# Two-layer hybrid SSM, convolution, feed-forward and mixture-of-experts backbone

A Trainium2 kernel in raw Bass, and a series of changes to it. Each change is traced through the code, then its result is given.

The kernel keeps a transposed activation `hT` on chip and runs two layers, each with an SSM branch and a convolution branch, followed by a dense feed-forward block in layer 0 and a mixture of experts at the end. Each engine has its own instruction stream: the tensor engine multiplies and transposes into the eight banks of `ps`, the Scalar and Vector engines evacuate and combine those banks, and DMAs stream weights into the `ring` slots. `work` is one large buffer in which many views, such as `T1`, `X`, `Fq` and `acc`, share columns at different times. The experts run in a hardware loop over `e` with eleven steps each, and a second phase runs when an expert receives more than 128 tokens. Every order between engines comes from counted semaphores, and `link` chains dependent Vector instructions.

## The inputs

The reference program's inputs, by name, type and shape:

~~~text
x: float32 [1, 256, 1024]
c: float32 [1, 1024]
ctx: float32 [1, 256, 1024]
c_ctx: float32 [1024]
w_ada: float32 [2, 1024, 6144]
b_ada: float32 [2, 6144]
g_pre_mix: float32 [2, 1024]
g_post_mix: float32 [2, 1024]
g_pre_ffn: float32 [2, 1024]
g_post_ffn: float32 [2, 1024]
w_in: float32 [2, 1024, 1536]
ssm_lam_re: float32 [2, 2, 32, 64]
ssm_lam_im: float32 [2, 2, 32, 64]
ssm_log_dt: float32 [2, 2, 32]
ssm_b_re: float32 [2, 2, 32, 64, 16]
ssm_b_im: float32 [2, 2, 32, 64, 16]
ssm_c_re: float32 [2, 2, 32, 16, 64]
ssm_c_im: float32 [2, 2, 32, 16, 64]
ssm_d: float32 [2, 512]
ssm_w_glu: float32 [2, 512, 512]
ssm_b_glu: float32 [2, 512]
conv_w: float32 [2, 31, 512]
conv_b: float32 [2, 512]
conv_ln_g: float32 [2, 512]
conv_ln_b: float32 [2, 512]
w_out: float32 [2, 1024, 1024]
ffn_w_gate: float32 [1, 1024, 2816]
ffn_w_up: float32 [1, 1024, 2816]
ffn_w_down: float32 [1, 2816, 1024]
moe_w_router: float32 [1, 1024, 8]
moe_b_router: float32 [1, 8]
moe_w_gate: float32 [1, 8, 1024, 2816]
moe_w_up: float32 [1, 8, 1024, 2816]
moe_w_down: float32 [1, 8, 2816, 1024]
~~~

## The kernel

This version passes the check below. Parts that the changes do not touch are left out, as marked.

~~~python
from contextlib import ExitStack
import concourse.bass as bass
from concourse import mybir
ALU = mybir.AluOpType
ACT = mybir.ActivationFunctionType
AX_X = mybir.AxisListType.X
F32 = mybir.dt.float32
I32 = mybir.dt.int32
U32 = mybir.dt.uint32
P = 128
HP = 64
TWO_PI = 6.283185307179586
PI = 3.1415925
ROUND = 12582912.0
TWO_PI_HI = 6.28125
TWO_PI_MID = 0.0019350051879882812
TWO_PI_LO = 3.0199159819e-07
UNROUTED = 1024.0
def hybrid_backbone(nc, x, c, ctx_in, c_ctx, w_ada, b_ada, g_pre_mix, g_post_mix, g_pre_ffn, g_post_ffn, w_in,
                    lam_re, lam_im, log_dt, b_re, b_im, c_re, c_im, ssm_d, w_glu, b_glu, conv_w, conv_b,
                    ln_g, ln_b, w_out, ffn_gate, ffn_up, ffn_down, router_w, router_b, moe_gate, moe_up,
                    moe_down, out):
    _, S, D = x.shape
    T = 2 * S
    L = w_ada.shape[0]
    KC = D // P
    DS = ssm_d.shape[1]
    MC = DS // P
    G, NS, GH = b_re.shape[2:]
    Q = G // 2
    HQ = Q // 2
    CL = P // GH
    NJ = T // CL
    NB = 8
    CW = conv_w.shape[1]
    PAD = CW // 2
    FF = ffn_gate.shape[2]
    FN = FF // P
    NM = w_ada.shape[2] // P
    NE = router_w.shape[2]
    FE = moe_gate.shape[3]
    EPS = 1e-6
    LAT = slice(S, T)
    ALL = slice(0, T)
    assert (S, D, L, DS, G, NS, GH, FN) == (256, 1024, 2, 512, 32, 64, 16, 22) and FE == FF
    with ExitStack() as stack:
        sems = {}
        def sem(name):
            if name not in sems:
                sems[name] = stack.enter_context(nc.semaphore(name))
            return sems[name]
        def sb(name, shape, dt=F32):
            return stack.enter_context(nc.sbuf_tensor(name, shape, dt))
        hT = sb("hT", [P, KC, T])
        aT = sb("aT", [P, KC, T])
        SLOT = KC * 512
        ring = sb("ring", [P, 4 * SLOT])
        WORK = 18944
        work = sb("work", [P, WORK])
        apad = sb("apad", [P, MC, 2, S + 2 * PAD])
        ps = stack.enter_context(nc.psum_tensor("ps", [P, 8, 512], F32))
        def view(start, dims, names, rest="", **kw):
            size = 1
            for d in dims:
                size *= d
            return work[:, start:start + size].rearrange(f"p ({names}) -> p {names}", **dict(zip(names.split(), dims)))
        E = view(0, [2, 2, HQ, (CL + 1) * GH], "d r q x")
        Wst = view(4608, [2, 2, HQ, P], "d r q x")
        K = view(8704, [2, 2, 4, P], "f a q x")
        Fq = view(10752, [2, 2, 4, P], "d r q x")
        Pst = view(10752, [2, 2, HQ, NJ], "d r q j")
        R = view(12800, [2, 2, 4, P], "d a q x")
        yt = view(12800, [CL, 256], "t x")
        X = view(14848, [2, 2, HQ, NJ], "d r q j")
        T1 = view(14848, [G, 4, GH], "g i h")
        U = view(16896, [G, NJ], "g j")
        GO = view(16896, [MC, T], "m t")
# ... lines 78 to 83 left out
        rows_w = work[0:L * CW, 13568:14080]
        rows_d = work[0:G, 14080:14336].rearrange("p (l s h) -> p l s h", l=L, s=CL)
        load_d = work[0:G, 14336:14368].rearrange("p (l h) -> p l h", l=L)
        load_dt = work[0:64, 14368:14370]
        dt = work[0:64, 14370:14372]
        zl = work[:, 4608:4864].rearrange("p (k x) -> p k x", k=4)
        dz = work[:, 4864:5760].rearrange("p (k x) -> p k x", k=14)
        hid = view(0, [FN, T], "f t")
        xg = view(0, [NE, KC, P], "e k s")
        Gt = view(8192, [NE, S], "e t")
        acc = view(10240, [KC, S], "k t")
        ysb = view(12288, [D], "n")
        ident = sb("ident", [P, P])
        ones = sb("ones", [P, P])
        iota_s = sb("iota_s", [P, P])
        before = sb("before", [P, P])
        eyeh = sb("eyeh", [P, GH])
        eps_t = sb("eps_t", [P, 1])
        vT = sb("vT", [P, 112])
        bT = sb("bT", [P, L * NM])
        cwT = sb("cwT", [P, MC, L * CW])
        dT = sb("dT", [P, L, G])
        spare = ring[:, 3 * SLOT:4 * SLOT]
        pw = spare[:, 0:1152].rearrange("p (r l d q s) -> p r l d q s", r=2, l=L, d=2, q=Q)
        aw = sb("aw", [P, 2, L, 2, Q, NB])
        pc = sb("pc", [P, 4, 64])
# ... lines 110 to 142 left out
        def slot(n):
            return ring[:, (n % 3) * SLOT:(n % 3 + 1) * SLOT]
        def cols(w, a, b, at=0):
            return at, w.shape[0] // P, b - a, w[:, a:b].rearrange("(k p) n -> p k n", p=P)
        ADA = NM // 4
        steps = [[cols(w_ada[l], 512 * i, 512 * i + 512)] for l in range(L) for i in range(ADA)]
        N_ADA = len(steps)
# ... lines 150 to 168 left out
        def weights(n, i=0):
            a, k, w, _ = steps[n][i]
            return slot(n)[:, a:a + k * w].rearrange("p (k w) -> p k w", k=k)
        def norm_cols(n):
            return LAT if n > 4 else ALL
        def streams(cs):
            return [(1, LAT)] if cs == LAT else [(0, slice(0, S)), (1, LAT)]
        GU = [ring[:, 4096 * i:4096 * (i + 1)].rearrange("p (a k f) -> p a k f", a=2, k=KC) for i in range(4)]
        DN = [None] * 3
# ... lines 178 to 185 left out
        NSTEP = FE // 256
        USES = [3, 3, 3, 2]
        DUSES = [4, 4, 3]
        block = stack.enter_context(nc.Block())
        @block.sync
        def _(sp):
            def load(n):
                if n >= 3:
                    sp.wait_ge(sem("step_used"), n - 2)
                for i, (_, _, _, src) in enumerate(steps[n]):
                    sp.dma_start(weights(n, i), src).then_inc(sem(f"ring_in{n % 3}"), 16)
# ... lines 197 to 208 left out
            def load_gu(e, c):
                for i, w in enumerate((moe_gate, moe_up)):
                    sp.dma_start(GU[c % 4][:, i], w[0, e, :, 256 * c:256 * c + 256].rearrange("(k p) n -> p k n", p=P))\
                        .then_inc(sem(f"gu_in{c % 4}"), 16)
            def load_dn(e, c):
                sp.dma_start(DN[c % 3], moe_down[0, e, 256 * c:256 * c + 256, :].rearrange("(f p) n -> p f n", p=P))\
                    .then_inc(sem(f"dn_in{c % 3}"), 16)
            def experts(ph):
                g0 = ph * NE * NSTEP
                if ph:
                    sp.wait_ge(sem("dn_done"), g0)
                else:
                    sp.wait_ge(sem("step_used"), len(steps))
                for c in range(4):
                    load_gu(0, c)
                sp.wait_ge(sem("moved"), 20 * (ph + 1))
                for c in range(3):
                    load_dn(0, c)
                def body(e, last):
                    for c in range(NSTEP):
                        if c + 4 < NSTEP or not last:
                            after = c if c + 4 < NSTEP else (8, 9, 10, 7)[c + 4 - NSTEP]
                            sp.wait_ge(sem("gu_done"), e * NSTEP + (g0 + after + 1))
                            load_gu(e if c + 4 < NSTEP else e + 1, (c + 4) % NSTEP)
                        if c >= 1 and (c + 2 < NSTEP or not last):
                            after = c - 1 if c + 2 < NSTEP else (9, 10)[c + 2 - NSTEP]
                            sp.wait_ge(sem("dn_done"), e * NSTEP + (g0 + after + 1))
                            load_dn(e if c + 2 < NSTEP else e + 1, (c + 2) % NSTEP)
                    if not last:
                        load_dn(e + 1, 2)
                with sp.Fori(0, NE - 1) as e:
                    body(e, False)
                body(NE - 1, True)
# ... lines 242 to 276 left out
        def _(act):
# ... lines 278 to 318 left out
            def prep(l, h):
                for qq in range(2):
                    n = 4 * l + 2 * h + qq
                    for i in range(4):
                        act.wait_ge(sem("w_turned"), 4 * n + i + 1)
                        act.activation(Wst[:, i // 2, i % 2, 4 * qq:4 * qq + 4, :],
                                       ps[:, i, :].rearrange("p (q x) -> p q x", q=4), ACT.Copy).then_inc(sem("w_copied"), 1)
                    for i in range(4):
                        d, r_ = i // 2, i % 2
                        b = Bb[:, r_, d, HQ * h + 4 * qq:HQ * h + 4 * qq + 4, :].rearrange("p q (s h) -> p q s h", s=1)
                        act.activation(Fq[:, d, r_].rearrange("p q (s h) -> p q s h", h=GH), b.broadcast_to([P, 4, CL, GH]),
                                       ACT.Copy).then_inc(sem("b_spread"), 1)
                    act.wait_ge(sem("r_ready"), n + 1)
                    if 2 * l + h:
                        act.wait_ge(sem("y_chunks"), 4 * (2 * l + h))
                    for s in range(CL):
                        row = slice(GH * s, GH * s + GH)
                        act.dma_start(K[row, qq, :, :, GH * s:P].rearrange("p a q x -> p (a q) x"),
                                      R[row, 0, :, :, 0:P - GH * s].rearrange("p a q x -> p (a q) x")).then_inc(sem("k_in"), 16)
                        if s:
                            act.dma_start(K[row, qq, :, :, 0:GH * s].rearrange("p a q x -> p (a q) x"),
                                          R[row, 1, :, :, P - GH - GH * s:P - GH].rearrange("p a q x -> p (a q) x")).then_inc(sem("k_in"), 16)
            def norm(n, src, ready):
                cs = norm_cols(n)
                for k in range(KC):
                    i = KC * n + k
                    ready(k)
                    if i >= 2:
                        act.wait_ge(sem("sq_used"), i - 1)
                    act.activation(sq[:, i % 2, cs], src(k), ACT.Square).then_inc(sem("sq_ready"), 1)
                act.wait_ge(sem("sq_used"), KC * n + KC)
                act.activation(std[:, cs], ps[:, 6, cs], ACT.Sqrt, bias=eps_t[:, 0:1], scale=1.0 / D)\
                    .then_inc(sem("std_ready"), 1)
            def shift(n):
                l, i = n // 4, 3 * (n % 4 // 2)
                for k in range(KC):
                    for j, (s, cols_) in enumerate(streams(norm_cols(n))):
                        act.wait_ge(sem(f"scaled{n}"), k * len(streams(norm_cols(n))) + j + 1)
                        act.activation(aT[:, k, cols_], aT[:, k, cols_], ACT.Identity,
                                       bias=modT[:, l, KC * i + k, s:s + 1]).then_inc(sem(f"a_ready{n}"), 1)
            prep(0, 0)
            for l in range(L):
                lat = LAT if l else ALL
                n0 = 4 * l
                norm(n0, lambda k: hT[:, k, norm_cols(n0)],
                     (lambda k: None) if l == 0 else (lambda k: act.wait_ge(sem("h_ready3"), k + 1)))
                shift(n0)
                for i in range(4):
                    act.wait_ge(sem(f"u_done{l}"), i + 1)
                    act.activation(T1[:, :, i, :], ps[:, i, :].rearrange("p (g h) -> p g h", h=GH), ACT.Copy).then_inc(sem(f"t1_copied{l}"), 1)
                for m in range(MC):
                    act.wait_ge(sem(f"vg_done{l}"), m + 1)
                    if m >= 2:
                        act.wait_ge(sem(f"gated{l}"), m - 1)
                    act.activation(sg[:, m % 2, lat], ps[:, 5 + 2 * (m % 2), lat], ACT.Sigmoid).then_inc(sem(f"vg_sig{l}"), 1)
                for h in range(2):
                    if 2 * l + h:
# ... lines 376 to 383 left out
                    for m in (2 * h, 2 * h + 1):
                        act.wait_ge(sem(f"conv_done{l}"), m + 1) if m % 2 == 0 else None
                        if m % 2 == 0:
                            act.activation(aT[:, MC + m, lat], ps[:, 7, lat], ACT.Identity,
                                           bias=vT[:, 72 + MC * l + m:73 + MC * l + m]).then_inc(sem(f"conv_copied{l}"), 1)
                    for i in range(4):
                        act.wait_ge(sem("y_chunks"), 4 * (2 * l + h) + i + 1)
# ... lines 391 to 394 left out
                    for i in range(2):
                        act.wait_ge(sem("z_turned"), 2 * (2 * l + h) + i + 1)
                        act.activation(aT[:, 2 * h + i, :].rearrange("p (j t) -> p j t", t=CL),
                                       ps[:, 4 + i, :].rearrange("p (t j) -> p j t", t=CL), ACT.Gelu_apprx_tanh)\
                            .then_inc(sem(f"z_ready{l}"), 1)
                    m = 2 * h + 1
                    act.wait_ge(sem(f"conv_done{l}"), m + 1)
                    act.activation(aT[:, MC + m, lat], ps[:, 7, lat], ACT.Identity,
                                   bias=vT[:, 72 + MC * l + m:73 + MC * l + m]).then_inc(sem(f"conv_copied{l}"), 1)
                for m in range(MC):
                    act.wait_ge(sem(f"glu_done{l}"), m + 1)
# ... lines 406 to 425 left out
                if l == 0:
                    for i in range(FN):
                        act.wait_ge(sem("ffn_done"), i + 1)
                        if i >= 2:
                            act.wait_ge(sem("hid_ready"), i - 1)
                        act.activation(sg[:, i % 2, :], ps[:, 2 * (i % 3), :], ACT.Silu).then_inc(sem("ffn_silu"), 1)
                    norm(3, lambda k: aT[:, k, :], lambda k: act.wait_ge(sem("y_copied3"), k + 1))
            act.wait_ge(sem("top2"), 1)
            act.activation(gw[:, :, 1:2], gw[:, :, 0:1], ACT.Exp).then_inc(sem("gate_exp"), 1)
            def experts(ph):
                for i in range(16):
                    act.wait_ge(sem("gathered"), 16 * ph + i + 1)
                    act.activation(xg[:, 4 * (i % 2):4 * (i % 2) + 4, i // 2, :],
                                   ps[:, i % 4, :].rearrange("p (e s) -> p e s", e=4), ACT.Copy).then_inc(sem("moved"), 1)
                for i in range(4):
                    act.wait_ge(sem("gates_turned"), 4 * ph + i + 1)
                    act.activation(Gt[:, 4 * (i % 2):4 * (i % 2) + 4, P * (i // 2):P * (i // 2) + P],
                                   ps[:, 4 + i, :].rearrange("p (e s) -> p e s", e=4), ACT.Copy).then_inc(sem("moved"), 1)
                with act.Fori(0, NE) as e:
                    for c_ in range(NSTEP):
                        g = ph * NE * NSTEP + c_
                        act.wait_ge(sem("gu_done"), e * NSTEP + (g + 1))
                        if c_ >= 2:
                            act.wait_ge(sem("hide_ready"), e * NSTEP + (g - 1))
                        act.activation(sge[:, c_ % 2, :], ps[:, c_ % 2, 0:256], ACT.Silu).then_inc(sem("sge_ready"), 1)
                    act.wait_ge(sem("dn_done"), e * NSTEP + (ph * NE * NSTEP + NSTEP))
                    act.activation(ysb[:, 0:512], ps[:, 2, :], ACT.Copy).then_inc(sem("ysb_ready"), 1)
            experts(0)
            act.wait_ge(sem("routed"), 1)
            over = act.value_load(most_i[0:1, 0:1], min_val=0, max_val=S)
            with act.If(over > P):
                experts(1)
            norm(7, lambda k: acc[:, k, :], lambda k: act.wait_ge(sem("summed"), 1))
        @block.tensor
        def _(pe):
            def mm(o, lhs, rhs, start=True, stop=True):
                return pe.matmul(o, lhs, rhs, start=start, stop=stop)
            def turn(o, i, n=P):
                return pe.transpose(o, i, ident[0:n, 0:n])
            def step_in(n):
                pe.wait_ge(sem(f"ring_in{n % 3}"), landed[n])
# ... lines 467 to 485 left out
            def turn_c(l):
                pe.wait_ge(sem("bc_in"), 16 * 40 * (l + 1))
                if l == 0:
                    pe.wait_ge(sem("par"), 5)
                for i in range(2):
                    for j in range(4):
                        last = turn(ps[:, i, P * j:P * j + P], Craw[:, i, j, :])
                    last.then_inc(sem("c_turned"), 1)
            def prep(l, h):
                for qq in range(2):
                    n = 4 * l + 2 * h + qq
                    if qq == 0 and h:
                        pe.wait_ge(sem(f"z_ready{l}"), 2)
                        pe.wait_ge(sem(f"conv_copied{l}"), 2)
                    elif qq == 0 and l:
                        pe.wait_ge(sem("t1_copied1"), 4)
                        pe.wait_ge(sem("gated1"), MC)
                    pe.wait_ge(sem("f_ready"), n + 1)
                    if n:
                        pe.wait_ge(sem("w_copied"), 4 * n)
                    else:
                        pe.wait_ge(sem("x_copied"), KC)
                    if qq == 0 and h == 0:
                        pe.wait_ge(sem("c_copied"), 2 * (l + 1))
                    for i in range(4):
                        for q in range(4):
                            last = turn(ps[:, i, P * q:P * q + P], Fq[:, i // 2, i % 2, q, :])
                        last.then_inc(sem("w_turned"), 1)
                    if n:
                        pe.wait_ge(sem("r_copied"), 4 * n)
                    pe.wait_ge(sem("b_spread"), 4 * (n + 1))
                    for d in range(2):
                        for a in range(2):
                            rows = slice(HP * a, HP * a + HP)
                            for q in range(4):
                                for r in range(2):
                                    last = mm(ps[:, 4 + 2 * d + a, P * q:P * q + P], Fq[rows, d, r, q, :],
                                              E[rows, d, r, 4 * qq + q, GH * d:GH * d + P], start=r == 0, stop=r == 1)
                            last.then_inc(sem("r_done"), 1)
            turn_c(0)
            prep(0, 0)
            pe.wait_ge(sem("silu_c"), 1)
            pe.wait_ge(sem("r_copied"), 8)
            mod_ps = ps[:, 7, 0:2 * L * NM]
            with pe.Fori(0, N_ADA // 3) as it:
# ... lines 531 to 538 left out
            def norm(n):
                cs = norm_cols(n)
                for k in range(KC):
                    pe.wait_ge(sem("sq_ready"), KC * n + k + 1)
                    mm(ps[:, 6, cs], ones[:], sq[:, (KC * n + k) % 2, cs], k == 0, k == KC - 1).then_inc(sem("sq_used"), 1)
            def conv(l, m):
                lat = slice(1, 2) if l else slice(0, 2)
                if m == 0:
                    pe.wait_ge(sem(f"gated{l}"), MC)
                if m % 2 == 0:
                    pe.wait_ge(sem("r_copied"), 8 * (2 * l + m // 2 + 1))
                if m >= 1:
                    pe.wait_ge(sem(f"conv_copied{l}"), m)
                o = ps[:, 7, LAT if l else ALL].rearrange("p (i t) -> p i t", t=S)
                for k in range(CW):
                    i = (l * MC + m) * CW + k
                    pe.wait_ge(sem("tap"), i + 1)
                    last = mm(o, dg[:, i % 4, :], apad[:, m, lat, k:k + S], k == 0, k == CW - 1)
                    last.then_inc(sem("tap_used"), 1)
                pe.wait_ge(sem("tap_used"), (l * MC + m + 1) * CW)
# ... lines 559 to 572 left out
            for l in range(L):
# ... lines 574 to 613 left out
                for h in range(2):
# ... lines 615 to 645 left out
                    conv(l, 2 * h + 1)
                pe.wait_ge(sem(f"z_ready{l}"), MC)
                step_in(at["glu", l])
                w = weights(at["glu", l])
# ... lines 650 to 654 left out
                pe.sem_inc(sem("step_used"), 1)
                pe.wait_ge(sem(f"conv_copied{l}"), MC)
                for m in range(MC):
                    last = mm(ps[:, 5, lat], ones[:], aT[:, MC + m, lat], m == 0, m == MC - 1)
# ... lines 659 to 689 left out
            for tt in range(2):
# ... lines 691 to 693 left out
                if tt == 0:
                    pe.wait_ge(sem("router_in"), 32)
                last = mm(ps[:, 4, NE * tt:NE * tt + NE], ones[0:1, :], br[:], False, True)
            last.then_inc(sem("logits"), 1)
            pe.wait_ge(sem("masked"), 2)
            mm(ps[:, 5, 0:NE], before[:], mask[:, 0], True, True)
            mm(ps[:, 5, NE:2 * NE], before[:], mask[:, 1], True, False)
            mm(ps[:, 5, NE:2 * NE], ones[:], mask[:, 0], False, True)
            mm(ps[:, 5, 2 * NE:3 * NE], ones[:], mask[:, 0], True, False)
            mm(ps[:, 5, 2 * NE:3 * NE], ones[:], mask[:, 1], False, True).then_inc(sem("counted"), 1)
            def experts(ph):
                g0 = ph * NE * NSTEP
                if ph:
                    pe.wait_ge(sem("acc_added"), 4 * NE + 1)
                for i in range(4):
                    for k in range(4):
                        last = turn(ps[:, i, P * k:P * k + P], aT[:, 4 * (i % 2) + k, S + P * (i // 2):S + P * (i // 2) + P])
                    last.then_inc(sem("ftok_turned"), 1)
                pe.wait_ge(sem("ftok_copied"), 4 * (ph + 1))
                pe.wait_ge(sem("selected"), 32 * (ph + 1))
                for i in range(16):
                    if i >= 4:
                        pe.wait_ge(sem("moved"), 20 * ph + i - 3)
                    for tt in range(2):
                        last = mm(ps[:, i % 4, :], ftok[:, tt, P * (i // 2):P * (i // 2) + P],
                                  Sel[:, tt, 4 * (i % 2):4 * (i % 2) + 4, :], tt == 0, tt == 1)
                    last.then_inc(sem("gathered"), 1)
                for i in range(4):
                    for j in range(4):
                        last = turn(ps[:, 4 + i, P * j:P * j + P], Sg[:, i // 2, 4 * (i % 2) + j, :])
                    last.then_inc(sem("gates_turned"), 1)
                pe.wait_ge(sem("moved"), 20 * (ph + 1))
                def down(e, c_):
                    g = g0 + c_
                    pe.wait_ge(sem(f"dn_in{c_ % 3}"), e * (16 * DUSES[c_ % 3]) + 16 * (ph * NE * DUSES[c_ % 3] + c_ // 3 + 1))
                    pe.wait_ge(sem("hide_ready"), e * NSTEP + (g + 1))
                    for f in range(2):
                        for nh in range(2):
                            last = mm(ps[:, 2 + nh, :], hide[:, c_ % 2, f, :], DN[c_ % 3][:, f, 512 * nh:512 * nh + 512],
                                      c_ == 0 and f == 0, c_ == NSTEP - 1 and f == 1)
                    last.then_inc(sem("dn_done"), 1)
                with pe.Fori(0, NE) as e:
                    for c_ in range(NSTEP):
                        g = g0 + c_
                        pe.wait_ge(sem(f"gu_in{c_ % 4}"), e * (32 * USES[c_ % 4]) + 32 * (ph * NE * USES[c_ % 4] + c_ // 4 + 1))
                        if c_ >= 2:
                            pe.wait_ge(sem("hide_ready"), e * NSTEP + (g - 1))
                        for j in range(2):
                            for f in range(2):
                                o = ps[:, c_ % 2, 256 * j + P * f:256 * j + P * f + P]
                                for k in range(KC):
                                    rhs = xg[:, bass.ds(e, 1), k, :].rearrange("p e s -> p (e s)")
                                    last = mm(o, GU[c_ % 4][:, j, k, P * f:P * f + P], rhs, k == 0, k == KC - 1)
                        last.then_inc(sem("gu_done"), 1)
                        if c_:
                            down(e, c_ - 1)
                    down(e, NSTEP - 1)
                    pe.wait_ge(sem("ysb_ready"), e * 2 + (2 * NE * ph + 2))
                    pe.wait_ge(sem("acc_added"), e * 4 + (4 * NE * ph + 1))
                    for k in range(KC):
                        rhs = Gt[:, bass.ds(e, 1), :].rearrange("p e t -> p (e t)")
                        last = mm(ps[:, 4 + k // 2, S * (k % 2):S * (k % 2) + S], ysb[:, P * k:P * k + P], rhs)
                        if k % 2:
                            last.then_inc(sem("spread"), 1)
            experts(0)
            pe.wait_ge(sem("routed"), 1)
            over = pe.value_load(most_i[0:1, 0:1], min_val=0, max_val=S)
            with pe.If(over > P):
# ... lines 762 to 770 left out
        def _(dve):
            count = [0]
            def link(ins):
                count[0] += 1
                ins.then_inc(sem("dve_chain"), 1)
                dve.wait_ge(sem("dve_chain"), count[0])
# ... lines 777 to 801 left out
            link(stt(dz[:, 7], dz[:, 0], -1.0, dz[:, 0], ALU.mult, ALU.max))
            ts_(dz[:, 1], dz[:, 7], -1.0, TWO_PI / 4, ALU.mult, ALU.add).then_inc(sem("angle"), 1)
            lr, li = zl[:, 2], zl[:, 3]
            link(tt_(dz[:, 8], lr, lr, ALU.mult))
# ... lines 806 to 821 left out
            def powers(table, br_, bi_, n, past):
# ... lines 823 to 825 left out
                for p in range(n + 1):
# ... lines 827 to 835 left out
                    if p < n and (p < n - 1 or past is not None):
# ... lines 837 to 841 left out
                        link(tt_(pc[:, nxt + 1], pc[:, nxt + 1], dz[:, 5], ALU.add))
            powers(pw, p1r, p1i, CL + 1, None)
            link(dve.tensor_copy(a1[:], pc[:, 0:2]))
            powers(aw, a1[:, 0], a1[:, 1], NB, a8)
            for s_, t_ in ((a1, a1s), (a8, a8s)):
                link(ts_(t_[:, 0], s_[:, 1], -1.0, None, ALU.mult))
                link(dve.tensor_copy(t_[:, 1], s_[:, 1]))
            def load_tables(l):
                dve.wait_ge(sem("bc_in"), 16 * 40 * (l + 1))
                b = [Braw[:, r].rearrange("p d (q h) -> p (d q) h", h=GH) for r in range(2)]
                o = [Bb[:, r].rearrange("p d q h -> p (d q) h") for r in range(2)]
                t = sg[:, 0, :].rearrange("p (x h) -> p x h", h=GH)
                k = [cf[:, r, 32 * l:32 * l + 32].rearrange("p (x h) -> p x h", h=1).broadcast_to([P, 32, GH]) for r in range(2)]
                link(tt_(o[0], b[0], k[0], ALU.mult))
                link(tt_(t, b[1], k[1], ALU.mult))
                link(tt_(o[0], o[0], t, ALU.subtract))
                link(tt_(o[1], b[1], k[0], ALU.mult))
                link(tt_(t, b[0], k[1], ALU.mult))
                tt_(o[1], o[1], t, ALU.add).then_inc(sem("bb_ready"), 1)
                dve.wait_ge(sem("bb_ready"), l + 1)
                for r in range(2):
                    dve.wait_ge(sem("c_turned"), 2 * l + r + 1)
                    dve.tensor_copy(Ct[:, r].rearrange("p d q h -> p (d q h)"), ps[:, r, :]).then_inc(sem("c_copied"), 1)
                dve.wait_ge(sem("c_copied"), 2 * l + 2)
            def cmul(o, u, v, n):
                t = sg[:].rearrange("p i t -> p (i t)")[:, 0:n].rearrange("p (q s h) -> p q s h", s=o[0].shape[2], h=GH)
                link(tt_(o[0], u[0], v[0], ALU.mult))
                link(tt_(t, u[1], v[1], ALU.mult))
                link(tt_(o[0], o[0], t, ALU.subtract))
                link(tt_(o[1], u[0], v[1], ALU.mult))
                link(tt_(t, u[1], v[0], ALU.mult))
                link(tt_(o[1], o[1], t, ALU.add))
            def prep(l, h):
                for qq in range(2):
                    n = 4 * l + 2 * h + qq
                    if qq == 0 and 2 * l + h:
                        dve.wait_ge(sem("y_chunks"), 4 * (2 * l + h))
                    if qq == 0:
                        for d in range(2):
                            for q0 in range(0, HQ, 4):
                                qs = slice(HQ * h + q0, HQ * h + q0 + 4)
                                o = [E[:, d, r, q0:q0 + 4].rearrange("p q (s h) -> p q s h", h=GH) for r in range(2)]
                                u = [Ct[:, r, d, qs].rearrange("p q (s h) -> p q s h", s=1).broadcast_to([P, 4, CL + 1, GH])
                                     for r in range(2)]
                                v = [pw[:, r, l, d, qs].rearrange("p q (s h) -> p q s h", h=1).broadcast_to([P, 4, CL + 1, GH])
                                     for r in range(2)]
                                cmul(o, u, v, 4 * (CL + 1) * GH)
                            link(ts_(E[:, d, 1], E[:, d, 1], -1.0, None, ALU.mult))
                    if n:
                        dve.wait_ge(sem("w_turned"), 4 * n)
                    for d in range(2):
                        qs = slice(HQ * h + 4 * qq, HQ * h + 4 * qq + 4)
                        o = [Fq[:, d, r].rearrange("p q (s h) -> p q s h", h=GH) for r in range(2)]
                        u = [Bb[:, r, d, qs].rearrange("p q (s h) -> p q s h", s=1).broadcast_to([P, 4, CL, GH]) for r in range(2)]
                        back = slice(CL - 1, None, -1) if d == 0 else slice(CL, 0, -1)
                        v = [pw[:, r, l, d, qs, back].rearrange("p q (s h) -> p q s h", h=1).broadcast_to([P, 4, CL, GH])
                             for r in range(2)]
                        cmul(o, u, v, 4 * CL * GH)
                    ts_(tick[:], eps_t[:], 0.0, None, ALU.mult).then_inc(sem("f_ready"), 1)
                    if n:
                        dve.wait_ge(sem("k_in"), 16 * 15 * n)
                    if qq == 0 and 2 * l + h:
                        dve.wait_ge(sem("z_turned"), 2 * (2 * l + h))
                    for i in range(4):
                        dve.wait_ge(sem("r_done"), 4 * n + i + 1)
                        dve.tensor_copy(R[:, i // 2, i % 2], ps[:, 4 + i, :].rearrange("p (q x) -> p q x", q=4))\
                            .then_inc(sem("r_copied"), 1)
                    dve.wait_ge(sem("r_copied"), 4 * n + 4)
                    diag = R[:, 0, :, :, 0:GH]
                    link(tt_(diag, diag, R[:, 1, :, :, P - GH:P], ALU.add))
                    t = sg[:, 0, 0:P].rearrange("p (a q h) -> p a q h", a=2, h=GH)
                    g0 = 2 * (HQ * h + 4 * qq)
                    dd = dT[:, l, g0:g0 + 8].rearrange("p (q a h) -> p a q h", a=2, h=1).broadcast_to([P, 2, 4, GH])
                    ey = eyeh[:].rearrange("p (a q h) -> p a q h", a=1, q=1).broadcast_to([P, 2, 4, GH])
                    link(tt_(t, ey, dd, ALU.mult))
                    tt_(diag, diag, t, ALU.add).then_inc(sem("r_ready"), 1)
            load_tables(0)
            prep(0, 0)
            dve.wait_ge(sem("step_used"), N_ADA)
            tt_(modT[:].rearrange("p l m s -> p (l m) s"), ps[:, 7, 0:2 * L * NM].rearrange("p (m s) -> p m s", s=2),
                bT[:].rearrange("p (m s) -> p m s", s=1).broadcast_to([P, L * NM, 2]), ALU.add).then_inc(sem("mod"), 1)
            dve.wait_ge(sem("mod"), 1)
            for l in range(L):
# ... lines 925 to 927 left out
            def norm(n):
                cs = norm_cols(n)
                dve.wait_ge(sem("std_ready"), n + 1)
                link(dve.reciprocal(rstd[:, cs], std[:, cs]))
            def scale(n):
                norm(n)
                for k in range(KC):
                    for s, cs in streams(norm_cols(n)):
                        stt(aT[:, k, cs], hT[:, k, cs], amp[:, n // 4, n % 4, k, s:s + 1], rstd[:, cs], ALU.mult, ALU.mult)\
                            .then_inc(sem(f"scaled{n}"), 1)
            def add_back(n, y):
                norm(n)
                ss = streams(norm_cols(n))
                for k in range(KC):
                    for s, cs in ss:
                        stt(y(k, cs), y(k, cs), amp[:, n // 4, n % 4, k, s:s + 1], rstd[:, cs], ALU.mult, ALU.mult)\
                            .then_inc(sem(f"y_scaled{n}"), 1)
                    if k:
                        dve.wait_ge(sem(f"y_scaled{n}"), len(ss) * k)
                        cs = norm_cols(n)
                        tt_(hT[:, k - 1, cs], hT[:, k - 1, cs], y(k - 1, cs), ALU.add).then_inc(sem(f"h_ready{n}"), 1)
                dve.wait_ge(sem(f"y_scaled{n}"), len(ss) * KC)
                cs = norm_cols(n)
                tt_(hT[:, KC - 1, cs], hT[:, KC - 1, cs], y(KC - 1, cs), ALU.add).then_inc(sem(f"h_ready{n}"), 1)
            def copy_y(n, y):
                for m in range(KC):
                    dve.wait_ge(sem(f"y_done{n}"), m + 1)
                    dve.tensor_copy(y(m, norm_cols(n)), ps[:, m % 4, norm_cols(n)]).then_inc(sem(f"y_copied{n}"), 1)
            def recur(l, h):
                qs = slice(HQ * h, HQ * h + HQ)
                def coef(table, d):
                    v = table[:].rearrange("p r (l d q) -> p r l d q", l=L, d=2)
                    return v[:, :, l, d, qs]
# ... lines 961 to 998 left out
                for d in range(2):
                    for r in range(2):
# ... lines 1001 to 1011 left out
                        link(tt_(ov[:, :, to], ov[:, :, to], xv[:, :, fr], ALU.add))
                ts_(tick[:], eps_t[:], 0.0, None, ALU.mult).then_inc(sem("p_ready"), 1)
            for l in range(L):
                lat = LAT if l else ALL
                n0 = 4 * l
                scale(n0)
                for m in range(MC):
                    dve.wait_ge(sem(f"vg_sig{l}"), m + 1)
                    st = slice(1, 2) if l else slice(0, 2)
                    tt_(apad[:, m, st, PAD:PAD + S], ps[:, 4 + 2 * (m % 2), lat].rearrange("p (i t) -> p i t", t=S),
                        sg[:, m % 2, lat].rearrange("p (i t) -> p i t", t=S), ALU.mult).then_inc(sem(f"gated{l}"), 1)
                if l:
                    load_tables(1)
# ... lines 1025 to 1035 left out
                for m in range(MC):
                    dve.wait_ge(sem(f"glu_sig{l}"), m + 1)
                    tt_(GO[:, m, lat], aT[:, m, lat], sg[:, m % 2, lat], ALU.mult).then_inc(sem(f"glu_used{l}"), 1)
                dve.wait_ge(sem(f"glu_used{l}"), MC)
                ts_(tick[:], eps_t[:], 0.0, None, ALU.mult).then_inc(sem(f"go_ready{l}"), MC)
                dve.wait_ge(sem(f"ln_sum{l}"), 1)
                link(ts_(rstd[:, lat], ps[:, 5, lat], 1.0 / DS, None, ALU.mult))
# ... lines 1043 to 1051 left out
                dve.wait_ge(sem(f"h_ready{n0 + 1}"), KC)
                scale(n0 + 2)
                if l == 0:
                    for i in range(FN):
                        dve.wait_ge(sem("ffn_silu"), i + 1)
                        tt_(hid[:, i, :], sg[:, i % 2, :], ps[:, 2 * (i % 3) + 1, :], ALU.mult).then_inc(sem("hid_ready"), 1)
                    copy_y(3, lambda k, cs: aT[:, k, cs])
                    add_back(3, lambda k, cs: aT[:, k, cs])
                    dve.wait_ge(sem("h_ready3"), KC)
            dve.memset(acc, 0.0).then_inc(sem("acc_added"), 1)
            dve.wait_ge(sem("logits"), 1)
            link(dve.tensor_copy(lg[:], ps[:, 4, 0:2 * NE].rearrange("p (i e) -> p i e", i=2)))
            for i in range(2):
                link(dve.max(top[:, i], lg[:, i]))
                link(dve.max_index(topi[:, i], top[:, i], lg[:, i]))
            link(dve.tensor_copy(topf[:], topi[:]))
            for i in range(2):
                for j in range(2):
                    link(ts_(hot[:, i, j], iota_s[:, 0:NE], topf[:, i, j:j + 1], None, ALU.is_equal))
            tt_(gw[:, :, 0:1], top[:, :, 1:2], top[:, :, 0:1], ALU.subtract).then_inc(sem("top2"), 1)
            for i in range(2):
# ... lines 1073 to 1077 left out
            for i in range(2):
                link(ts_(gate[:, i], hot[:, i, 0], gw[:, i, 3:4], None, ALU.mult))
                link(stt(gate[:, i], hot[:, i, 1], gw[:, i, 2:3], gate[:, i], ALU.mult, ALU.add))
            dve.wait_ge(sem("counted"), 1)
            dve.wait_ge(sem("masked"), 2)
            link(stt(slot_of[:], ps[:, 5, 0:2 * NE].rearrange("p (i e) -> p i e", i=2), UNROUTED, mask[:], ALU.add, ALU.mult))
            link(ts_(slot_of[:], slot_of[:], -UNROUTED, None, ALU.add))
            link(dve.tensor_reduce(most[:], ps[:, 5, 2 * NE:3 * NE], AX_X, ALU.max))
            dve.tensor_copy(most_i[:], most[:]).then_inc(sem("routed"), 1)
            def experts(ph):
                if ph:
                    ts_(slot_of[:], slot_of[:], -float(P), None, ALU.add).then_inc(sem("slots_down"), 1)
                    dve.wait_ge(sem("slots_down"), 1)
                for i in range(4):
                    dve.wait_ge(sem("ftok_turned"), 4 * ph + i + 1)
                    dve.tensor_copy(ftok[:, i // 2, 512 * (i % 2):512 * (i % 2) + 512], ps[:, i, :])\
                        .then_inc(sem("ftok_copied"), 1)
                for i in range(2):
                    for e in range(NE):
                        ts_(Sel[:, i, e, :], iota_s[:], slot_of[:, i, e:e + 1], None, ALU.is_equal).then_inc(sem("selected"), 1)
                        ts_(Sg[:, i, e, :], iota_s[:], slot_of[:, i, e:e + 1], gate[:, i, e:e + 1], ALU.is_equal, ALU.mult)\
                            .then_inc(sem("selected"), 1)
                with dve.Fori(0, NE) as e:
                    for c_ in range(NSTEP):
                        g = ph * NE * NSTEP + c_
                        dve.wait_ge(sem("sge_ready"), e * NSTEP + (g + 1))
                        if c_ >= 2:
                            dve.wait_ge(sem("dn_done"), e * NSTEP + (g - 1))
                        tt_(hide[:, c_ % 2], sge[:, c_ % 2, :].rearrange("p (f s) -> p f s", f=2),
                            ps[:, c_ % 2, 256:512].rearrange("p (f s) -> p f s", f=2), ALU.mult).then_inc(sem("hide_ready"), 1)
                    dve.wait_ge(sem("dn_done"), e * NSTEP + (ph * NE * NSTEP + NSTEP))
                    dve.tensor_copy(ysb[:, 512:1024], ps[:, 3, :]).then_inc(sem("ysb_ready"), 1)
                    for i in range(4):
                        dve.wait_ge(sem("spread"), e * 4 + (4 * NE * ph + i + 1))
                        a = acc[:, 2 * i:2 * i + 2, :].rearrange("p k t -> p (k t)")
                        tt_(a, a, ps[:, 4 + i, :], ALU.add).then_inc(sem("acc_added"), 1)
                dve.wait_ge(sem("acc_added"), 4 * NE * (ph + 1) + 1)
            dve.wait_ge(sem("acc_added"), 1)
            experts(0)
            dve.wait_ge(sem("routed"), 1)
            over = dve.value_load(most_i[0:1, 0:1], min_val=0, max_val=S)
            with dve.If(over > P):
                experts(1)
            ts_(tick[:], eps_t[:], 0.0, None, ALU.mult).then_inc(sem("summed"), 1)
            add_back(7, lambda k, cs: acc[:, k, :])
            for i in range(4):
                dve.wait_ge(sem("out_turned"), i + 1)
                ins = dve.tensor_copy(hT[:, 4 * (i // 2) + 2 * (i % 2):4 * (i // 2) + 2 * (i % 2) + 2, 0:S],
                                      ps[:, i, :].rearrange("p (k t) -> p k t", t=S))
                link(ins) if i % 2 == 0 else ins.then_inc(sem("rows_out"), 1)
_INS = ["x", "c", "ctx", "c_ctx", "w_ada", "b_ada", "g_pre_mix", "g_post_mix", "g_pre_ffn", "g_post_ffn", "w_in",
        "ssm_lam_re", "ssm_lam_im", "ssm_log_dt", "ssm_b_re", "ssm_b_im", "ssm_c_re", "ssm_c_im", "ssm_d",
        "ssm_w_glu", "ssm_b_glu", "conv_w", "conv_b", "conv_ln_g", "conv_ln_b", "w_out", "ffn_w_gate", "ffn_w_up",
        "ffn_w_down", "moe_w_router", "moe_b_router", "moe_w_gate", "moe_w_up", "moe_w_down"]
_OUTS = [((1, 256, 1024), "float32")]
def kernel(**inputs):
# ... lines 1134 to 1139 left out
    for name in _INS:
        a = _np.ascontiguousarray(inputs[name])
        arrays[f"in_{name}_dram"] = a
        args.append(nc.dram_tensor(f"in_{name}_dram", a.shape, _mybir.dt.from_np(a.dtype), kind="ExternalInput").ap())
    for i, (shape, dtype) in enumerate(_OUTS):
        dt = _mybir.dt.from_np(_np.dtype(dtype))
        args.append(nc.dram_tensor(f"out_{i}_dram", shape, dt, kind="ExternalOutput").ap())
# ... lines 1147 to 1151 left out
~~~

## The check

Each version is built for the chip and then run in the instruction-level simulator with its race detector on. The run must end, and the outputs must be finite and agree with the reference within bounds. A version can fail by a data race (a PSUM bank conflict among them), a semaphore race, a deadlock, NaN or inf, wrong values, a read of memory that it has not written, or a refusal by the build. The simulator fills memory that was never written with NaN and refuses most reads of bytes that still belong to an earlier tile.

## Change 1, to the kernel above

~~~diff
--- before.py
+++ after.py
@@ -93,6 +93,8 @@
         Gt = view(8192, [NE, S], "e t")
         acc = view(10240, [KC, S], "k t")
         ysb = view(12288, [D], "n")
+        Sel = ring_sel = None
+        down_at = 13312
         ident = sb("ident", [P, P])
         ones = sb("ones", [P, P])
         iota_s = sb("iota_s", [P, P])
@@ -545,8 +547,6 @@
                 lat = slice(1, 2) if l else slice(0, 2)
                 if m == 0:
                     pe.wait_ge(sem(f"gated{l}"), MC)
-                if m % 2 == 0:
-                    pe.wait_ge(sem("r_copied"), 8 * (2 * l + m // 2 + 1))
                 if m >= 1:
                     pe.wait_ge(sem(f"conv_copied{l}"), m)
                 o = ps[:, 7, LAT if l else ALL].rearrange("p (i t) -> p i t", t=S)
@@ -704,7 +704,7 @@
             def experts(ph):
                 g0 = ph * NE * NSTEP
                 if ph:
-                    pe.wait_ge(sem("acc_added"), 4 * NE + 1)
+                    pe.wait_ge(sem("acc_added"), 4 * NE)
                 for i in range(4):
                     for k in range(4):
                         last = turn(ps[:, i, P * k:P * k + P], aT[:, 4 * (i % 2) + k, S + P * (i // 2):S + P * (i // 2) + P])
@@ -723,6 +723,8 @@
                         last = turn(ps[:, 4 + i, P * j:P * j + P], Sg[:, i // 2, 4 * (i % 2) + j, :])
                     last.then_inc(sem("gates_turned"), 1)
                 pe.wait_ge(sem("moved"), 20 * (ph + 1))
+                if ph == 0:
+                    pe.wait_ge(sem("acc_zero"), 1)
                 def down(e, c_):
                     g = g0 + c_
                     pe.wait_ge(sem(f"dn_in{c_ % 3}"), e * (16 * DUSES[c_ % 3]) + 16 * (ph * NE * DUSES[c_ % 3] + c_ // 3 + 1))
@@ -749,7 +751,7 @@
                             down(e, c_ - 1)
                     down(e, NSTEP - 1)
                     pe.wait_ge(sem("ysb_ready"), e * 2 + (2 * NE * ph + 2))
-                    pe.wait_ge(sem("acc_added"), e * 4 + (4 * NE * ph + 1))
+                    pe.wait_ge(sem("acc_added"), e * 4 + 4 * NE * ph)
                     for k in range(KC):
                         rhs = Gt[:, bass.ds(e, 1), :].rearrange("p e t -> p (e t)")
                         last = mm(ps[:, 4 + k // 2, S * (k % 2):S * (k % 2) + S], ysb[:, P * k:P * k + P], rhs)
@@ -1058,7 +1060,7 @@
                     copy_y(3, lambda k, cs: aT[:, k, cs])
                     add_back(3, lambda k, cs: aT[:, k, cs])
                     dve.wait_ge(sem("h_ready3"), KC)
-            dve.memset(acc, 0.0).then_inc(sem("acc_added"), 1)
+            dve.memset(acc, 0.0).then_inc(sem("acc_zero"), 1)
             dve.wait_ge(sem("logits"), 1)
             link(dve.tensor_copy(lg[:], ps[:, 4, 0:2 * NE].rearrange("p (i e) -> p i e", i=2)))
             for i in range(2):
@@ -1111,8 +1113,8 @@
                         dve.wait_ge(sem("spread"), e * 4 + (4 * NE * ph + i + 1))
                         a = acc[:, 2 * i:2 * i + 2, :].rearrange("p k t -> p (k t)")
                         tt_(a, a, ps[:, 4 + i, :], ALU.add).then_inc(sem("acc_added"), 1)
-                dve.wait_ge(sem("acc_added"), 4 * NE * (ph + 1) + 1)
-            dve.wait_ge(sem("acc_added"), 1)
+                dve.wait_ge(sem("acc_added"), 4 * NE * (ph + 1))
+            dve.wait_ge(sem("acc_zero"), 1)
             experts(0)
             dve.wait_ge(sem("routed"), 1)
             over = dve.value_load(most_i[0:1, 0:1], min_val=0, max_val=S)
~~~

The change moves the `acc` memset onto its own semaphore `acc_zero`, lowers the `acc_added` thresholds by one, drops the `r_copied` wait from `conv`, and adds placeholder names. Two things are to be checked: whether the copies into `R` have read bank 7 of `ps` before `conv` writes it, and whether every `acc_added` wait still matches the increments that precede it.

On the Vector engine `prep` copies `ps[:, 4 + i, :]` into `R`, so `i = 3` reads bank 7. In `prep(0, 1)` with `qq = 1`, `n` is 3 and the copies are `r_copied` increments 13 to 16. The tensor engine's `prep` waits for `r_copied` 12 and `f_ready` 4, and that `f_ready` tick is issued ahead of the four copies.

The deleted line held `conv(0, 2)` for 8 * (0 + 1 + 1) = 16, a count fed by `r_done` 16, so `conv(0, 2)` follows `prep(0, 1)`. Its head now waits for `conv_copied0` 2, which counts Scalar reads of bank 7, and `tap`, which concerns `dg`. Neither covers copy 16. The first matmul of `conv(0, 2)` can write bank 7 while the Vector engine reads it. The Trainium skill's page "PSUM — Partial Sum Buffer" states that hardware does not arbitrate such a pair.

`acc_added` now rises four times per expert, and its thresholds `4 * NE`, `e * 4 + 4 * NE * ph` and `4 * NE * (ph + 1)` match. `acc_zero` gets its one increment from the memset. The fault is the unordered access to bank 7.

Verdict: it fails with a data race.

Result: the version failed with a data race.

~~~text
PsumBankConflict: PSUM bank conflict (core 0): PE WRITE(ps) and the earlier DVE READ(ps) both use PSUM bank 7, partitions 0-31, and nothing orders them: the earlier instruction is DVE instruction #527 and engine PE is only synchronized with DVE instructions through #523. Two engines may not access one 2048-byte PSUM bank within the same 32-partition quadrant at the same time, reads included and whether or not their bytes overlap (here partitions 0-127 on DVE and 0-127 on PE): the bank is one single-ported RAM per partition and the hardware does not arbitrate. On trn2 the NEFF runs to completion and NRT reports TRAINIUM_NC_ERROR_TYPE_PSUM_COLLISION (NRT_EXEC_COMPLETED_WITH_ERR, code 1004), a colliding read can return corrupted data and a colliding Activation or DVE write is mostly dropped; measured for every pairing of a PE write, an Activation read or write and a DVE read or write in one block, clean across quadrants and across banks. Order the two with a semaphore wait, or put them on different banks. (neuron-cc's scheduler fences such pairs, in a pass concourse does not run; Tile serializes the accesses to each PSUM bank.)
[cut]
~~~

## Change 2, to the kernel above

~~~diff
--- before.py
+++ after.py
@@ -749,7 +749,7 @@
                             down(e, c_ - 1)
                     down(e, NSTEP - 1)
                     pe.wait_ge(sem("ysb_ready"), e * 2 + (2 * NE * ph + 2))
-                    pe.wait_ge(sem("acc_added"), e * 4 + (4 * NE * ph + 1))
+                    pe.wait_ge(sem("acc_added"), e * 4 + 4 * NE * ph)
                     for k in range(KC):
                         rhs = Gt[:, bass.ds(e, 1), :].rearrange("p e t -> p (e t)")
                         last = mm(ps[:, 4 + k // 2, S * (k % 2):S * (k % 2) + S], ysb[:, P * k:P * k + P], rhs)
~~~

The change lowers by one the `acc_added` count for which the tensor engine waits before the matmuls that increment `spread`. Two things are to be checked: whether all four adds of the previous expert have read banks 4 to 7 of `ps` before those matmuls overwrite them, and whether the memset of `acc` is still ordered before the first add into `acc`.

`acc_added` rises once for the memset and four times per expert, so in phase 0 it stands at 4e + 1 after expert e − 1. The new threshold 4e leaves out only the last add, `i = 3`, which reads bank 7. The line above still waits for `ysb_ready` 2e + 2. Each expert gives two increments, one per engine, and those of expert e + 1 need `dn_done` counts that the tensor engine issues later. The Vector engine's copy into `ysb[:, 512:1024]` for expert e is therefore included. It stands behind the four adds of expert e − 1, and "PSUM — Partial Sum Buffer" in the Trainium skill gives the Vector queue as strict FIFO. Banks 4 to 7 have been read. In phase 1 the head's wait for `4 * NE + 1` covers the whole first phase.

At e = 0 of phase 0 the threshold is 0, but these matmuls read `ysb` and `Gt` and never touch `acc`. Between the memset and `experts(0)` the Vector engine executes `dve.wait_ge(sem("acc_added"), 1)`. Only the memset can supply that increment, so it precedes the first add.

Verdict: it passes the check.

Result: the version passed the check.

## Change 3, on top of change 2

This one passes the check and is taken as given; later changes start from it.

~~~diff
--- before.py
+++ after.py
@@ -93,6 +93,8 @@
         Gt = view(8192, [NE, S], "e t")
         acc = view(10240, [KC, S], "k t")
         ysb = view(12288, [D], "n")
+        Sel = ring_sel = None
+        down_at = 13312
         ident = sb("ident", [P, P])
         ones = sb("ones", [P, P])
         iota_s = sb("iota_s", [P, P])
@@ -494,12 +496,6 @@
             def prep(l, h):
                 for qq in range(2):
                     n = 4 * l + 2 * h + qq
-                    if qq == 0 and h:
-                        pe.wait_ge(sem(f"z_ready{l}"), 2)
-                        pe.wait_ge(sem(f"conv_copied{l}"), 2)
-                    elif qq == 0 and l:
-                        pe.wait_ge(sem("t1_copied1"), 4)
-                        pe.wait_ge(sem("gated1"), MC)
                     pe.wait_ge(sem("f_ready"), n + 1)
                     if n:
                         pe.wait_ge(sem("w_copied"), 4 * n)
@@ -704,7 +700,7 @@
             def experts(ph):
                 g0 = ph * NE * NSTEP
                 if ph:
-                    pe.wait_ge(sem("acc_added"), 4 * NE + 1)
+                    pe.wait_ge(sem("acc_added"), 4 * NE)
                 for i in range(4):
                     for k in range(4):
                         last = turn(ps[:, i, P * k:P * k + P], aT[:, 4 * (i % 2) + k, S + P * (i // 2):S + P * (i // 2) + P])
@@ -723,6 +719,8 @@
                         last = turn(ps[:, 4 + i, P * j:P * j + P], Sg[:, i // 2, 4 * (i % 2) + j, :])
                     last.then_inc(sem("gates_turned"), 1)
                 pe.wait_ge(sem("moved"), 20 * (ph + 1))
+                if ph == 0:
+                    pe.wait_ge(sem("acc_zero"), 1)
                 def down(e, c_):
                     g = g0 + c_
                     pe.wait_ge(sem(f"dn_in{c_ % 3}"), e * (16 * DUSES[c_ % 3]) + 16 * (ph * NE * DUSES[c_ % 3] + c_ // 3 + 1))
@@ -1058,7 +1056,7 @@
                     copy_y(3, lambda k, cs: aT[:, k, cs])
                     add_back(3, lambda k, cs: aT[:, k, cs])
                     dve.wait_ge(sem("h_ready3"), KC)
-            dve.memset(acc, 0.0).then_inc(sem("acc_added"), 1)
+            dve.memset(acc, 0.0).then_inc(sem("acc_zero"), 1)
             dve.wait_ge(sem("logits"), 1)
             link(dve.tensor_copy(lg[:], ps[:, 4, 0:2 * NE].rearrange("p (i e) -> p i e", i=2)))
             for i in range(2):
@@ -1111,8 +1109,8 @@
                         dve.wait_ge(sem("spread"), e * 4 + (4 * NE * ph + i + 1))
                         a = acc[:, 2 * i:2 * i + 2, :].rearrange("p k t -> p (k t)")
                         tt_(a, a, ps[:, 4 + i, :], ALU.add).then_inc(sem("acc_added"), 1)
-                dve.wait_ge(sem("acc_added"), 4 * NE * (ph + 1) + 1)
-            dve.wait_ge(sem("acc_added"), 1)
+                dve.wait_ge(sem("acc_added"), 4 * NE * (ph + 1))
+            dve.wait_ge(sem("acc_zero"), 1)
             experts(0)
             dve.wait_ge(sem("routed"), 1)
             over = dve.value_load(most_i[0:1, 0:1], min_val=0, max_val=S)
~~~

## Change 4, on top of change 3

~~~diff
--- before.py
+++ after.py
@@ -496,6 +496,12 @@
             def prep(l, h):
                 for qq in range(2):
                     n = 4 * l + 2 * h + qq
+                    if qq == 0 and h:
+                        pe.wait_ge(sem(f"z_ready{l}"), 2)
+                        pe.wait_ge(sem(f"conv_copied{l}"), 2)
+                    elif qq == 0 and l:
+                        pe.wait_ge(sem("t1_copied1"), 4)
+                        pe.wait_ge(sem("gated1"), MC)
                     pe.wait_ge(sem("f_ready"), n + 1)
                     if n:
                         pe.wait_ge(sem("w_copied"), 4 * n)
@@ -541,8 +547,6 @@
                 lat = slice(1, 2) if l else slice(0, 2)
                 if m == 0:
                     pe.wait_ge(sem(f"gated{l}"), MC)
-                if m % 2 == 0:
-                    pe.wait_ge(sem("r_copied"), 8 * (2 * l + m // 2 + 1))
                 if m >= 1:
                     pe.wait_ge(sem(f"conv_copied{l}"), m)
                 o = ps[:, 7, LAT if l else ALL].rearrange("p (i t) -> p i t", t=S)
@@ -848,7 +852,8 @@
                 dve.wait_ge(sem("bc_in"), 16 * 40 * (l + 1))
                 b = [Braw[:, r].rearrange("p d (q h) -> p (d q) h", h=GH) for r in range(2)]
                 o = [Bb[:, r].rearrange("p d q h -> p (d q) h") for r in range(2)]
-                t = sg[:, 0, :].rearrange("p (x h) -> p x h", h=GH)
+                t = X.rearrange("p d r q j -> p (d r q j)")[:, 0:512].rearrange("p (x h) -> p x h", h=GH) if False else \
+                    work[:, 14848:14848 + 512].rearrange("p (x h) -> p x h", h=GH)
                 k = [cf[:, r, 32 * l:32 * l + 32].rearrange("p (x h) -> p x h", h=1).broadcast_to([P, 32, GH]) for r in range(2)]
                 link(tt_(o[0], b[0], k[0], ALU.mult))
                 link(tt_(t, b[1], k[1], ALU.mult))
@@ -861,14 +866,15 @@
                     dve.wait_ge(sem("c_turned"), 2 * l + r + 1)
                     dve.tensor_copy(Ct[:, r].rearrange("p d q h -> p (d q h)"), ps[:, r, :]).then_inc(sem("c_copied"), 1)
                 dve.wait_ge(sem("c_copied"), 2 * l + 2)
-            def cmul(o, u, v, n):
-                t = sg[:].rearrange("p i t -> p (i t)")[:, 0:n].rearrange("p (q s h) -> p q s h", s=o[0].shape[2], h=GH)
+            def cmul(o, u, v, n, sign):
+                t = work[:, 14848:14848 + n].rearrange("p (q s h) -> p q s h", s=o[0].shape[2], h=GH)
                 link(tt_(o[0], u[0], v[0], ALU.mult))
                 link(tt_(t, u[1], v[1], ALU.mult))
                 link(tt_(o[0], o[0], t, ALU.subtract))
                 link(tt_(o[1], u[0], v[1], ALU.mult))
                 link(tt_(t, u[1], v[0], ALU.mult))
                 link(tt_(o[1], o[1], t, ALU.add))
+                return t
             def prep(l, h):
                 for qq in range(2):
                     n = 4 * l + 2 * h + qq
@@ -876,14 +882,13 @@
                         dve.wait_ge(sem("y_chunks"), 4 * (2 * l + h))
                     if qq == 0:
                         for d in range(2):
-                            for q0 in range(0, HQ, 4):
-                                qs = slice(HQ * h + q0, HQ * h + q0 + 4)
-                                o = [E[:, d, r, q0:q0 + 4].rearrange("p q (s h) -> p q s h", h=GH) for r in range(2)]
-                                u = [Ct[:, r, d, qs].rearrange("p q (s h) -> p q s h", s=1).broadcast_to([P, 4, CL + 1, GH])
-                                     for r in range(2)]
-                                v = [pw[:, r, l, d, qs].rearrange("p q (s h) -> p q s h", h=1).broadcast_to([P, 4, CL + 1, GH])
-                                     for r in range(2)]
-                                cmul(o, u, v, 4 * (CL + 1) * GH)
+                            qs = slice(HQ * h, HQ * h + HQ)
+                            o = [E[:, d, r].rearrange("p q (s h) -> p q s h", h=GH) for r in range(2)]
+                            u = [Ct[:, r, d, qs].rearrange("p q (s h) -> p q s h", s=1).broadcast_to([P, HQ, CL + 1, GH])
+                                 for r in range(2)]
+                            v = [pw[:, r, l, d, qs].rearrange("p q (s h) -> p q s h", h=1).broadcast_to([P, HQ, CL + 1, GH])
+                                 for r in range(2)]
+                            cmul(o, u, v, HQ * (CL + 1) * GH, -1)
                             link(ts_(E[:, d, 1], E[:, d, 1], -1.0, None, ALU.mult))
                     if n:
                         dve.wait_ge(sem("w_turned"), 4 * n)
@@ -891,10 +896,10 @@
                         qs = slice(HQ * h + 4 * qq, HQ * h + 4 * qq + 4)
                         o = [Fq[:, d, r].rearrange("p q (s h) -> p q s h", h=GH) for r in range(2)]
                         u = [Bb[:, r, d, qs].rearrange("p q (s h) -> p q s h", s=1).broadcast_to([P, 4, CL, GH]) for r in range(2)]
-                        back = slice(CL - 1, None, -1) if d == 0 else slice(CL, 0, -1)
-                        v = [pw[:, r, l, d, qs, back].rearrange("p q (s h) -> p q s h", h=1).broadcast_to([P, 4, CL, GH])
+                        lo = 1 - d
+                        v = [pw[:, r, l, 1 - d, qs, lo:lo + CL].rearrange("p q (s h) -> p q s h", h=1).broadcast_to([P, 4, CL, GH])
                              for r in range(2)]
-                        cmul(o, u, v, 4 * CL * GH)
+                        cmul(o, u, v, 4 * CL * GH, 1)
                     ts_(tick[:], eps_t[:], 0.0, None, ALU.mult).then_inc(sem("f_ready"), 1)
                     if n:
                         dve.wait_ge(sem("k_in"), 16 * 15 * n)
@@ -907,7 +912,7 @@
                     dve.wait_ge(sem("r_copied"), 4 * n + 4)
                     diag = R[:, 0, :, :, 0:GH]
                     link(tt_(diag, diag, R[:, 1, :, :, P - GH:P], ALU.add))
-                    t = sg[:, 0, 0:P].rearrange("p (a q h) -> p a q h", a=2, h=GH)
+                    t = work[:, 14848:14848 + P].rearrange("p (a q h) -> p a q h", a=2, h=GH)
                     g0 = 2 * (HQ * h + 4 * qq)
                     dd = dT[:, l, g0:g0 + 8].rearrange("p (q a h) -> p a q h", a=2, h=1).broadcast_to([P, 2, 4, GH])
                     ey = eyeh[:].rearrange("p (a q h) -> p a q h", a=1, q=1).broadcast_to([P, 2, 4, GH])
@@ -1084,8 +1089,7 @@
             dve.tensor_copy(most_i[:], most[:]).then_inc(sem("routed"), 1)
             def experts(ph):
                 if ph:
-                    ts_(slot_of[:], slot_of[:], -float(P), None, ALU.add).then_inc(sem("slots_down"), 1)
-                    dve.wait_ge(sem("slots_down"), 1)
+                    link(ts_(slot_of[:], slot_of[:], -float(P), None, ALU.add))
                 for i in range(4):
                     dve.wait_ge(sem("ftok_turned"), 4 * ph + i + 1)
                     dve.tensor_copy(ftok[:, i // 2, 512 * (i % 2):512 * (i % 2) + 512], ps[:, i, :])\
~~~

The change restores the `prep` waits, drops `conv`'s `r_copied` wait, moves scratch from `sg` to `work`, builds `E` in wider steps, re-indexes `pw` for `Fq`, and replaces `slots_down` with `link`. Two things are to be checked: whether the copies into `R` have read bank 7 of `ps` before `conv` writes it, and whether `T1` and `X` are dead wherever the scratch is written.

In layer 0, `prep(0, 1)` ends with `n = 3`: its matmuls raise `r_done` to 16, and the Vector engine answers with four copies into `R`, the last of them out of bank 7. The tensor engine's waits for the Vector engine in that round are `f_ready` 4, raised ahead of the copies, and `r_copied` 12, which ends with `n = 2`. The deleted line asked for `r_copied` 16 at `m = 2`, so `conv(0, 2)` stands behind `prep(0, 1)`. What remains there is `conv_copied0` 2, counting Scalar reads, and `tap` for `dg`. The restored waits stand at the head of `prep`, before these copies exist. The first matmul into `ps[:, 7, ...]` is unordered against the copy that reads bank 7, on all four quadrants.

`T1` and `X` both begin at column 14848. In layer 1 the Scalar engine fills `T1` before the `gated1` products, and `load_tables(1)` follows them. Its 512 scratch columns cover groups 0 to 7 of `T1`, and `cmul` for `E` then covers 8 * 9 * 16 = 1152 columns. That second fault lies in layer 1, so the bank 7 race of layer 0 is met first.

Verdict: it fails with a data race.

Result: the version failed with a data race.

~~~text
PsumBankConflict: PSUM bank conflict (core 0): PE WRITE(ps) and the earlier DVE READ(ps) both use PSUM bank 7, partitions 0-31, and nothing orders them: the earlier instruction is DVE instruction #503 and engine PE is only synchronized with DVE instructions through #499. Two engines may not access one 2048-byte PSUM bank within the same 32-partition quadrant at the same time, reads included and whether or not their bytes overlap (here partitions 0-127 on DVE and 0-127 on PE): the bank is one single-ported RAM per partition and the hardware does not arbitrate. On trn2 the NEFF runs to completion and NRT reports TRAINIUM_NC_ERROR_TYPE_PSUM_COLLISION (NRT_EXEC_COMPLETED_WITH_ERR, code 1004), a colliding read can return corrupted data and a colliding Activation or DVE write is mostly dropped; measured for every pairing of a PE write, an Activation read or write and a DVE read or write in one block, clean across quadrants and across banks. Order the two with a semaphore wait, or put them on different banks. (neuron-cc's scheduler fences such pairs, in a pass concourse does not run; Tile serializes the accesses to each PSUM bank.)
[cut]
~~~
